# A change to a kernel

A Trainium2 kernel in Tile. Each change is traced through the code before it is run; then its result is given, and at the end why.

## The inputs

From the reference program:

~~~python
D_MODEL = 1024
BATCH = 1
SEQ = 512
DEPTH = 1
PLE_DIM = 256
D_MIX = D_MODEL
D_SSM = D_MIX // 2
SSM_GROUP = 16
N_SSM_GROUPS = D_SSM // SSM_GROUP
SSM_STATE = 64
D_SGU = D_MIX - D_SSM
SGU_CHUNK = 128
N_SGU_HEADS = 4
SGU_HEAD_DIM = D_SGU // N_SGU_HEADS
D_IN = D_SSM + 2 * D_SGU
PEER_HEADS = 8
PEER_NKEYS = 128
PEER_NEXPERTS = PEER_NKEYS * PEER_NKEYS
PEER_TOPK = 16
PEER_HALF = 128
PEER_QDIM = 2 * PEER_HALF
PEER_BLOCK = 128
EPS = 1e-6
kernel_name = "hymba_s5_sgu_peer_block"
_first_inputs = setup_inputs
_narrow_inputs = setup_inputs
~~~

The reference program's inputs, by name, type and shape:

~~~text
x: float32 [1, 512, 1024]
p: float32 [1, 1, 512, 256]
ln_mix_g: float32 [1, 1024]
w_in: float32 [1, 1024, 1536]
s5_a_re: float32 [1, 32, 64]
s5_a_im: float32 [1, 32, 64]
s5_log_dt: float32 [1, 32]
s5_b_re: float32 [1, 32, 64, 16]
s5_b_im: float32 [1, 32, 64, 16]
s5_c_re: float32 [1, 32, 16, 64]
s5_c_im: float32 [1, 32, 16, 64]
s5_d: float32 [1, 512]
glu_w: float32 [1, 512, 512]
glu_b: float32 [1, 512]
sgu_ln_g: float32 [1, 512]
sgu_ln_b: float32 [1, 512]
sgu_ws: float32 [1, 4, 128, 128]
sgu_b: float32 [1, 4, 128]
out_norm_ssm: float32 [1, 512]
out_norm_sgu: float32 [1, 512]
w_out: float32 [1, 1024, 1024]
ln_ffn_g: float32 [1, 1024]
peer_wq: float32 [1, 1024, 2048]
peer_keys: float32 [1, 8, 2, 128, 128]
peer_u: float32 [1, 16384, 1024]
peer_v: float32 [1, 16384, 1024]
ple_norm_g: float32 [1, 1024]
ple_w_gate: float32 [1, 1024, 1024]
ple_w_proj: float32 [1, 256, 1024]
final_g: float32 [1024]
~~~

## The kernel

This version passes the check below. Parts that the changes do not touch are left out, as marked.

~~~python
import math
from contextlib import ExitStack
import concourse.bass as bass
import concourse.tile as tile
from concourse import mybir
from concourse.masks import make_identity
from concourse._compat import with_exitstack
F32 = mybir.dt.float32
F32R = mybir.dt.float32r
BF16 = mybir.dt.bfloat16
I32 = mybir.dt.int32
U32 = mybir.dt.uint32
AF = mybir.ActivationFunctionType
ALU = mybir.AluOpType
AX = mybir.AxisListType
PSUM = bass.MemoryType.PSUM
P = 128
D = 1024
T = 512
NT = T // P
ND = D // P
DS = 512
NF = DS // P
NPAIR = 16
L = 4
NJ = T // L
H = 8
K = 16
NK = 128
EPS = 1e-6
NEG = -3.0e38
MAGIC = 12582912.0
CHAIN0 = 44
NS = 128
TD = T - NS
TC = 32
NDC = TD // TC
RG = 4
NAHEAD = 34
AHEAD = 32
HB = 4
NSC = 12
WB = 3
W8 = 4
BACK = "VVVV"
SCE = "GVVV"
XSE = "VVAV"
RENG = "VVVV"
UEV = "AAAA"
LNE = "VVVG"
WENG = "VGGGVGGGGGGG"
OA = 3
OB = 3
OHE = ("PAVV", "PAVV", "PAVV", "PAVV", "PAVV", "PPVV")
GBEG = 3
GEND = 8
WGE = "VVVVV"
SEND = 6
NEXT = 0
VPRE = 16
PARTS = 4
PRE0 = 10
PRE = 24
PREX = 1
PREY = 1
COLS = {}
# ... lines 67 to 71 left out
NCOL = _o
ROWS = {"ln_g": (0, 512), "ln_b": (512, 512), "ffn": (1024, 1024), "fin": (2048, 1024)}
NROW = 3072
NCAND = 16 + 7 * 8 + 8
class Interleaved:
    def __init__(self, eng):
        self.eng, self.queue = eng, []
    def __getattr__(self, name):
        f = getattr(self.eng, name)
        def issue(*a, **k):
            r = f(*a, **k)
            self.pump(1)
            return r
        return issue
    def pump(self, n=None):
        while self.queue and n != 0:
            self.queue.pop(0)()
            n = None if n is None else n - 1
class Deferred:
    def __init__(self, eng):
        self.eng, self.ops = eng, []
    def __getattr__(self, name):
        f = getattr(self.eng, name)
        return lambda *a, **k: self.ops.append(lambda: f(*a, **k))
    def take(self):
        ops, self.ops = self.ops, []
        return ops
def merged(*lists):
    out = []
    lists = [list(x) for x in lists]
    while any(lists):
        for x in lists:
            if x:
                out.append(x.pop(0))
    return out
@with_exitstack
def tile_hybrid_block(ctx: ExitStack, tc: tile.TileContext, x, p_t, cols_d, rows_d, w_in, s5_b, s5_c, glu_w, ws_t,
                      w_out, wq, keys_t, uv, ut, ple_wg, ple_wp, out, dbg=None):
    nc = tc.nc
    V, S, G, PE = Interleaved(nc.vector), nc.scalar, nc.gpsimd, nc.tensor
    def dump(name, ap):
        if dbg is not None and name in dbg:
            nc.sync.dma_start(dbg[name], ap)
    base = ctx.enter_context(tc.tile_pool(name="base", bufs=1))
    ident = base.tile([P, P], F32, name="ident")
    make_identity(nc, ident)
    cols = base.tile([P, NCOL], F32, name="cols")
    nc.sync.dma_start(cols, cols_d)
    mhalf = base.tile([P, 16], F32, name="mhalf")
    G.memset(mhalf, -0.5)
    ones = base.tile([P, 2], F32, name="ones")
    G.memset(ones, 1.0)
    def col(name, j=0, n=1):
        o, _ = COLS[name]
        return cols[:, o + j:o + j + n]
    def row_tile(pool, name, t=None):
        o, n = ROWS[name]
        if t is None:
            t = pool.tile([P, n], F32, name="row_" + name)
        nc.sync.dma_start(t, bass.AP(tensor=rows_d.tensor, offset=rows_d.offset + o, ap=[[0, P], [1, n]]))
        return t
    small = ctx.enter_context(tc.tile_pool(name="small", bufs=4))
    psums = ExitStack()
    psa, psb = (psums.enter_context(tc.tile_pool(name=n, bufs=4, space=PSUM)) for n in ("psa", "psb"))
    ps = psb
    def pst(name, pool=None):
        return (pool or ps).tile([P, 512], F32, name=name, tag="ps")
    def rstd_of(ss, n, inv):
        r = small.tile([P, n], F32, name="rstd", tag=f"rstd{n}")
        G.tensor_scalar(r, ss, inv, EPS, op0=ALU.mult, op1=ALU.add)
        G.tensor_tensor(r, r, mhalf[:, :n], op=ALU.pow)
        return r
    def mm3(o, lhs, rhs, start, stop):
        (lh, ll), (rh, rl) = lhs, rhs
        PE.matmul(o, lh, rh, start=start, stop=False)
        PE.matmul(o, lh, rl, start=False, stop=False)
        PE.matmul(o, ll, rh, start=False, stop=stop)
    def split_sb(hi, lo, src, eng=None):
        S.copy(hi, src)
        (eng or V).tensor_tensor(lo, src, hi.bitcast(F32), op=ALU.subtract)
    def split_scaled(hi, lo, src, scale):
        S.activation(hi, src, AF.Copy, scale=scale)
        V.scalar_tensor_tensor(lo, src, scale, hi.bitcast(F32), op0=ALU.mult, op1=ALU.subtract)
    def w_load(src, nk, n):
        w = stage.tile([P, nk, n], F32, name="wstage", tag="wstage")
        nc.sync.dma_start(w, src.rearrange("(a p) n -> p a n", p=P))
        return w
    def w_split(w, pool, name, eng, tag=None, bufs=1):
        nk, n = w.shape[1], w.shape[2]
        hi = pool.tile([P, nk, n], F32R, name=name + "h", tag=(tag or name) + "h", bufs=bufs)
        lo = pool.tile([P, nk, n], F32R, name=name + "l", tag=(tag or name) + "l", bufs=bufs)
        split_sb(hi, lo, w, eng)
        return [(hi[:, a, :], lo[:, a, :]) for a in range(nk)]
    def cmul(e, o_re, o_im, ar, ai, br, bi, t1):
        e.tensor_tensor(t1, ai, bi, op=ALU.mult)
        e.tensor_tensor(o_re, ar, br, op=ALU.mult)
        e.tensor_tensor(o_re, o_re, t1, op=ALU.subtract)
        e.tensor_tensor(t1, ai, br, op=ALU.mult)
        e.tensor_tensor(o_im, ar, bi, op=ALU.mult)
        e.tensor_tensor(o_im, o_im, t1, op=ALU.add)
    dpool = ctx.enter_context(tc.tile_pool(name="dram", bufs=1, space=bass.MemoryType.DRAM))
    hsb = base.tile([P, NT, D], F32, name="hsb")
    front = ExitStack()
    fp = front.enter_context(tc.tile_pool(name="front", bufs=1))
    stage = front.enter_context(tc.tile_pool(name="stage", bufs=3))
    s5 = ExitStack()
    sp = s5.enter_context(tc.tile_pool(name="s5", bufs=1, side="right"))
    fw = s5.enter_context(tc.tile_pool(name="fw", bufs=2, side="right"))
    win = ExitStack()
    wp = win.enter_context(tc.tile_pool(name="win", bufs=1))
    wt = win.enter_context(tc.tile_pool(name="wint", bufs=WB))
    ysT = [fp.tile([P, T], F32, name=f"ysT{f}") for f in range(NF)]
    gu_ = fp.tile([P, NT, 512], F32, name="gu")
    gu = [gu_[:, i, :] for i in range(NT)]
    gv = [fp.tile([P, 512], F32, name=f"gv{i}") for i in range(NT)]
    u4 = sp.tile([P, NPAIR, NJ], F32, name="u4")
    for i in range(NT):
        nc.sync.dma_start(hsb[:, i, :], x[i * P:(i + 1) * P, :])
    b_pad = sp.tile([P, 2, NPAIR, 32], F32, name="b_pad")
    c_pad = sp.tile([P, 2, NPAIR, 32], F32, name="c_pad")
    nc.sync.dma_start(b_pad, s5_b)
    nc.sync.dma_start(c_pad, s5_c)
    def w_part(off, c):
        st = w_load(w_in[2 * c * P:(2 * c + 2) * P, off:off + 512], 2, 512)
        return w_split(st, wt, "win", V if WENG[4 * (off // 512) + c] == "V" else G, bufs=WB)
    xss = small.tile([P, NT], F32, name="xss")
# ... lines 198 to 205 left out
    def transpose_split(pool, tiles, gain, name, dest=None):
        n = tiles[0].shape[-1] // P
        res = []
        for c in range(n):
            pt = pst("ptr")
            for i in range(NT):
                PE.transpose(pt[:, i * P:(i + 1) * P], tiles[i][:, c * P:(c + 1) * P], ident)
            if dest:
                hi, lo = dest[c]
            else:
                hi, lo = (pool.tile([P, T], F32R, name=f"{name}{z}{c}") for z in "hl")
            split_scaled(hi, lo, pt, col(gain, c))
            res.append((hi, lo))
        return res
# ... lines 220 to 230 left out
                e = S.copy if UEV[q] == "A" else V.tensor_copy
                e(u4[32 * t:32 * t + 32, f * 4 + q, :], pz[f][32 * q:32 * q + 32, t:T:L])
    pjd = dpool.tile([NT, P, D], F32, name="pjd")
# ... lines 234 to 248 left out
    W = V
    cnt = [0]
    def pt16(name=None):
        cnt[0] += 1
        return sp.tile(pq, F32, name=name or f"s5p{cnt[0]}")
    def g_ts(o, i, s1, s2, op0, op1=None):
        if op1 is None:
            W.tensor_scalar(o, i, s1, None, op0=op0)
        else:
            W.tensor_scalar(o, i, s1, s2, op0=op0, op1=op1)
    def g_tt(o, a, b, op):
        W.tensor_tensor(o, a, b, op=op)
    LN2H, LN2L = 0.693359375, -2.12194440e-4
    def round_(o, i):
        g_ts(o, i, MAGIC, None, ALU.add)
        g_ts(o, o, MAGIC, None, ALU.subtract)
    def exp16(src, name):
        xx, n, r, q = (sp.tile(pq, F32, name=f"e{z}", tag=f"e{z}") for z in "xnrq")
# ... lines 267 to 276 left out
        ni = sp.tile(pq, I32, name="eni", tag="eni")
# ... lines 278 to 306 left out
    qc, qs = pt16(), pt16()
# ... lines 308 to 310 left out
    W.scalar_tensor_tensor(qs, qm, 1.0, t2, op0=ALU.is_equal, op1=ALU.subtract)
    e1c, e1s = pt16(), pt16()
    cmul(W, e1c, e1s, qc, qs, cr, sr, t1)
    pwr = sp.tile([P, NPAIR, L], F32, name="pwr")
    pwi = sp.tile([P, NPAIR, L], F32, name="pwi")
# ... lines 316 to 323 left out
    t3, t4_ = pt16(), pt16()
    def csquare(src):
        o = (pt16(), pt16())
        cmul(W, o[0], o[1], *src, *src, t3)
        g_tt(t3, o[0], o[0], ALU.mult)
        g_tt(t4_, o[1], o[1], ALU.mult)
        g_tt(t3, t3, t4_, ALU.add)
        g_ts(t3, t3, -0.5, 1.5, ALU.mult, ALU.add)
        g_tt(o[0], o[0], t3, ALU.mult)
        g_tt(o[1], o[1], t3, ALU.mult)
        return o
# ... lines 335 to 351 left out
    nci = sp.tile([P, NPAIR, 32], F32, name="nci")
    G.tensor_scalar(nci, c_pad[:, 1], -1.0, None, op0=ALU.mult)
    prr, pri = (sp.tile([P, NPAIR, L - 1], F32, name=f"pr{z}") for z in "ri")
# ... lines 355 to 357 left out
    RR, QQ, WW, TT, PV, GG, HH = {}, {}, {}, {}, {}, {}, {}
    def s5_r(g, e):
        g4 = slice(4 * g, 4 * g + 4)
        rr, ri = (fw.tile([P, 4, L, 32], F32, name=f"rr{z}", bufs=2) for z in "ri")
        t3 = fw.tile([P, 4, L - 1, 32], F32, name="t3")
        one = lambda a: a[:, g4, None].to_broadcast([P, 4, 32])
        cmul(e, rr[:, :, 3, :], ri[:, :, 3, :], one(co_re), one(co_im), b_pad[:, 0, g4, :], b_pad[:, 1, g4, :],
             t3[:, :, 0, :])
        shp = [P, 4, L - 1, 32]
        cmul(e, rr[:, :, 0:3, :], ri[:, :, 0:3, :], prr[:, g4, :, None].to_broadcast(shp),
             pri[:, g4, :, None].to_broadcast(shp), rr[:, :, 3:4, :].to_broadcast(shp),
             ri[:, :, 3:4, :].to_broadcast(shp), t3)
        RR[g] = rr, ri
    def s5_q(g):
        g4 = slice(4 * g, 4 * g + 4)
        qr, nqi = (fw.tile([P, 4, L, 32], F32, name=f"q{z}") for z in "ri")
        tq = fw.tile([P, 4, L, 32], F32, name="tq", bufs=1)
        a_r, a_i = (a[:, g4, :, None].to_broadcast([P, 4, L, 32]) for a in (pwr, pwi))
        c_r, c_i = (a[:, g4, None, :].to_broadcast([P, 4, L, 32]) for a in (c_pad[:, 0], nci))
        G.tensor_tensor(tq, a_i, c_i, op=ALU.mult)
        G.tensor_tensor(qr, a_r, c_r, op=ALU.mult)
        G.tensor_tensor(qr, qr, tq, op=ALU.add)
        G.tensor_tensor(tq, a_i, c_r, op=ALU.mult)
        G.tensor_tensor(nqi, a_r, c_i, op=ALU.mult)
        G.tensor_tensor(nqi, nqi, tq, op=ALU.subtract)
        QQ[g] = qr, nqi
    def s5_par(g):
        rr, ri = RR.pop(g)
        flat = lambda a: a.rearrange("p t c -> p (t c)")
        t4 = fw.tile([P, 4, L, 32], F32, name="t4")
# ... lines 388 to 393 left out
        w4 = [fw.tile([P, 4, P], F32, name=f"w4{z}") for z in "ri"]
        for z, src in enumerate((rr, ri)):
# ... lines 396 to 408 left out
    def s5_pv(g):
        w4 = WW.pop(g)
        pv = [pst("pv") for _ in range(2)]
        for z in range(2):
            for q in range(4):
                PE.matmul(pv[z][:, q * P:(q + 1) * P], w4[z][:, q, :], u4[:, 4 * g + q, :], start=True, stop=True)
        PV[g] = [a.rearrange("p (q j) -> p q j", q=4) for a in pv]
    def s5_scan(g):
# ... lines 417 to 419 left out
        dre, dim_, tm = (fw.tile([P, 4, NJ], F32, name=f"sc{z}", bufs=1) for z in range(3))
        gre, gim = (fw.tile([P, 4, NJ], F32, name=f"sg{z}", bufs=2) for z in range(2))
# ... lines 422 to 436 left out
    def s5_back(g, e):
        gre, gim = GG.pop(g)
        hre, him = (fw.tile([P, 4, NJ], F32, name=f"hs{z}", bufs=1) for z in range(2))
        tm2 = fw.tile([P, 4, NJ], F32, name="tm2", bufs=1)
        cmul(V if e == "V" else G, hre, him, rc[:, 4 * g:4 * g + 4, :], rs[:, 4 * g:4 * g + 4, :], gre, gim, tm2)
        HH[g] = hre, him
    def s5_out(g):
        (qr, nqi), t4, (hre, him) = QQ.pop(g), TT.pop(g), HH.pop(g)
        flat = lambda a: a.rearrange("p t c -> p (t c)")
        py = pst("py")
        for q in range(4):
            o = py[:, q * P:(q + 1) * P]
            PE.matmul(o, flat(t4[:, q]), u4[:, 4 * g + q, :], start=True, stop=False)
            PE.matmul(o, flat(qr[:, q]), hre[:, q, :], start=False, stop=False)
            PE.matmul(o, flat(nqi[:, q]), him[:, q, :], start=False, stop=True)
        for q in range(4):
            for t in range(L):
                S.activation(ysT[g][32 * q:32 * q + 32, t:T:L], py[32 * t:32 * t + 32, q * P:(q + 1) * P], AF.Gelu)
    rc = sp.tile([P, NPAIR, NJ], F32, name="rc")
    rs = sp.tile([P, NPAIR, NJ], F32, name="rs")
# ... lines 457 to 462 left out
    while n < NJ:
        en = es.pop(0)
        tt = fw.tile([P, NPAIR, NJ // 2], F32, name="tt", bufs=1)
# ... lines 466 to 494 left out
    rp_ = late.enter_context(tc.tile_pool(name="late", bufs=1, side="right"))
# ... lines 496 to 498 left out
    for f in range(NF):
        hi = rp_.tile([P, T], F32R, name=f"ysh{f}")
        lo = rp_.tile([P, T], F32R, name=f"ysl{f}")
# ... lines 502 to 504 left out
    for fo in range(NF):
        pg = pst("pg")
# ... lines 507 to 509 left out
        sg = rp_.tile([P, T], F32, name="sg", bufs=2)
        S.activation(sg, pg, AF.Sigmoid, bias=col("glu_b", fo))
        V.tensor_tensor(ysT[fo], ysT[fo], sg, op=ALU.mult)
        hi = rp_.tile([P, T], F32R, name=f"mixh{fo}")
        lo = rp_.tile([P, T], F32R, name=f"mixl{fo}")
        split_scaled(hi, lo, ysT[fo], col("on_ssm", fo))
        mixs.append((hi, lo))
        S.activation(ysT[fo], ysT[fo], AF.Square)
    wo = [w_split(w_load(w_out[c * P:(c + 1) * P, :], 1, D), rp_, f"wos{c}", G if c % 2 else V)[0] for c in range(NF)]
    prs = pst("prs")
    for i in range(NT):
        for f in range(NF):
            PE.matmul(prs[:, 2 * i:2 * i + 2], ysT[f][:, i * P:(i + 1) * P], ones, start=f == 0, stop=f == NF - 1)
    rss = small.tile([P, 2 * NT], F32, name="rss")
    V.tensor_copy(rss, prs[:, 0:2 * NT])
    rss = rstd_of(rss, 2 * NT, 1.0 / DS)
    def out_mm(mix, wo, i, o):
        po = pst("po", psa)
        for c in range(NF):
            mh, ml = mix[c]
            wh, wl = wo[c]
            mm3(po, (mh[:, i * P:(i + 1) * P], ml[:, i * P:(i + 1) * P]),
                (wh[:, o * 512:(o + 1) * 512], wl[:, o * 512:(o + 1) * 512]), c == 0, c == NF - 1)
        return po
    for i in range(NT):
        for o in range(2):
            hs = hsb[:, i, o * 512:(o + 1) * 512]
            V.scalar_tensor_tensor(hs, out_mm(mixs, wo, i, o), rss[:, 2 * i:2 * i + 1], hs, op0=ALU.mult, op1=ALU.add)
    mid = ExitStack()
    mp = mid.enter_context(tc.tile_pool(name="mid", bufs=1))
    mw = mid.enter_context(tc.tile_pool(name="midw", bufs=1))
    def wo_part(c):
        return w_split(w_load(w_out[c * P:(c + 1) * P, :], 1, D), mp, "w8", G if c % 2 else V, bufs=W8)[0]
    ln_g, ln_b = row_tile(mp, "ln_g"), row_tile(mp, "ln_b")
    wsm = mp.tile([P, NF, P], F32, name="wsm")
    nc.sync.dma_start(wsm, ws_t)
    for h in range(NF):
        G.affine_select(wsm[:, h, :], wsm[:, h, :], pattern=[[1, P]], compare_op=ALU.is_ge, fill=0.0, base=0,
                        channel_multiplier=-1)
    def norm_v(i):
        st = small.tile([P, NF, 6], F32, name="bnst")
        mv = small.tile([P, NF, 2], F32, name="bnmv")
# ... lines 552 to 554 left out
        r = small.tile([P, NF], F32, name="lnr")
        G.tensor_scalar(r, mv[:, :, 1], 1.0, EPS, op0=ALU.mult, op1=ALU.add)
        G.tensor_tensor(r, r, mhalf[:, :NF], op=ALU.pow)
        for h in range(NF):
            sl = slice(h * P, (h + 1) * P)
            V.tensor_scalar(gv[i][:, sl], gv[i][:, sl], mv[:, h, 0:1], r[:, h:h + 1], op0=ALU.subtract, op1=ALU.mult)
        (V if LNE[i] == "V" else G).tensor_tensor(gv[i], gv[i], ln_g, op=ALU.mult)
        G.tensor_tensor(gv[i], gv[i], ln_b, op=ALU.add)
    def mix_v(i):
        pm = pst("pm")
        for h in range(NF):
            PE.matmul(pm[:, h * P:(h + 1) * P], wsm[:, h, :], gv[i][:, h * P:(h + 1) * P], start=True, stop=True)
        for h in range(NF):
            sl = slice(h * P, (h + 1) * P)
            V.scalar_tensor_tensor(gu[i][:, sl], pm[:, sl], col("bs", h), gu[i][:, sl], op0=ALU.add, op1=ALU.mult)
        ss = small.tile([P, 1], F32, name="ssg")
        S.activation(gv[i], gu[i], AF.Square, accum_out=ss)
        V.tensor_scalar(gu[i], gu[i], rstd_of(ss, 1, 1.0 / DS), None, op0=ALU.mult)
# ... lines 573 to 577 left out
    hss = small.tile([P, NT], F32, name="hss")
    hr_ = []
    for i in range(NT):
# ... lines 581 to 583 left out
        S.activation(gu_.rearrange("p (z a) n -> p z (a n)", z=2)[:, i % 2], hsb[:, i, :], AF.Square,
                     accum_out=hss[:, i:i + 1])
        hr_.append(rstd_of(hss[:, i:i + 1], 1, 1.0 / D))
    late.close()
    mid.close()
    front.close()
    psums.close()
    ps = ctx.enter_context(tc.tile_pool(name="ps", bufs=6, space=PSUM))
    ps2 = ctx.enter_context(tc.tile_pool(name="ps2", bufs=2, space=PSUM))
    dump("h", hsb)
    ctx.enter_context(tc.manual_schedule())
    peer = ExitStack()
    pp = peer.enter_context(tc.tile_pool(name="peer", bufs=1))
    idx = pp.tile([P, H * K], I32, name="idx")
    gates = [pp.tile([P, H * K], F32, name="gate0")]
    hrow0 = pp.tile([P, D], F32, name="hrow0")
    ub = peer.enter_context(tc.tile_pool(name="ub", bufs=2))
    gab = peer.enter_context(tc.tile_pool(name="gab", bufs=NAHEAD))
    gd = dpool.tile([NDC, P, NK * TC], F32, name="gd")
    ret = ExitStack()
    rp = ret.enter_context(tc.tile_pool(name="ret", bufs=1))
    iota = rp.tile([P, NK], F32, name="iota")
    G.iota(iota, pattern=[[1, NK]], base=0, channel_multiplier=0, allow_small_or_imprecise_dtypes=True)
    qs = ExitStack()
    qp = qs.enter_context(tc.tile_pool(name="qp", bufs=1))
    gates += [qp.tile([P, H * K], F32, name=f"gate{i}") for i in range(1, NT)]
    i12 = [qp.tile([P, 2, H * K], F32, name=f"i12_{i}") for i in range(NT)]
    tops = [qp.tile([P, H, K], F32, name=f"tops{i}") for i in range(NT)]
    number = qp.tile([P, K, K], BF16, name="number")
    V.tensor_copy(number, iota[:, 0:K, None].to_broadcast([P, K, K]))
    qw = qs.enter_context(tc.tile_pool(name="qw", bufs=2))
    rw = qs.enter_context(tc.tile_pool(name="retw", bufs=2))
    ga, BS, QT = {}, {}, {}
    NB = 2 * H + NK
    def b_load(n):
        if n < NB:
            BS[n] = ub.tile([P, ND, P], F32, name="ust", bufs=3)
            nc.sync.dma_start(BS[n], wq[n] if n < 2 * H else ut[n - 2 * H])
    def b_split(n):
        if n < NB:
            hi = ub.tile([P, ND, P], F32R, name="uh")
            lo = ub.tile([P, ND, P], F32R, name="ul")
            split_sb(hi, lo, BS[n], G)
            BS[n] = hi, lo
    def b_mm(n):
        if n >= NB:
            return
        hi, lo = BS.pop(n)
        p_ = pst("pq", ps2)
        t0 = 0 if n < 2 * H else NS
        for c in range(ND):
            mm3(p_[:, 0:T - t0], (hi[:, c, :], lo[:, c, :]), (hn[c][0][:, t0:T], hn[c][1][:, t0:T]), c == 0, c == ND - 1)
        if n < 2 * H:
            QT[n] = qw.tile([P, T], F32, name="qt")
            S.copy(QT[n], p_)
        else:
            ga[n - 2 * H] = gab.tile([P, TD], F32, name="ga")
            S.activation(ga[n - 2 * H], p_[:, 0:TD], AF.Gelu)
    def b_step(n):
        b_load(n + 3)
        b_split(n + 1)
        b_mm(n)
    keys = qw.tile([P, 2 * H, NK], F32, name="keys", bufs=1)
    hp = ExitStack()
    hpool = hp.enter_context(tc.tile_pool(name="hrows", bufs=1))
    hrow = [hrow0] + [hpool.tile([P, D], F32, name=f"hrow{i}") for i in range(1, NT)]
    for n in range(3):
        b_load(n)
    g_ffn = row_tile(hpool, "ffn")
    nc.sync.dma_start(keys, keys_t)
    for i in range(NT):
        V.tensor_scalar(hrow[i], hsb[:, i, :], hr_[i], None, op0=ALU.mult)
    hn4 = [[pp.tile([P, 4, T], F32R, name=f"hn{z}{c}") for z in "hl"] for c in range(2)]
# ... lines 657 to 659 left out
    V.tensor_tensor(hrow0, hrow0, g_ffn, op=ALU.mult)
    hp.close()
    def top16(lists):
        lists = [(v, d, x, rw.tile([P, P], F32, name="scr", bufs=4)[:, 0:x.shape[-1]]) for v, d, x in lists]
        for v, d, x, y in lists:
            V.max(v[:, 0:8], x)
        for v, d, x, y in lists:
            V.match_replace(y, v[:, 0:8], x, NEG)
        for v, d, x, y in lists:
            V.max(v[:, 8:16], y)
        for v, d, x, y in lists:
            V.max_index(d[:, 0:8], v[:, 0:8], x)
        for v, d, x, y in lists:
            V.max_index(d[:, 8:16], v[:, 8:16], y)
    def choose(i, h0, s16, i16, between=None):
        fid = rw.tile([P, 2, HB, K], BF16, name="fid")
        V.tensor_copy(fid, i16.rearrange("p h z k -> p z h k"))
        cand = rw.tile([P, HB, NCAND], F32, name="cand")
        s1, s2 = s16[:, :, 0, :], s16[:, :, 1, :]
        V.tensor_tensor(cand[:, :, 0:16], s2, s1[:, :, 0:1].to_broadcast([P, HB, 16]), op=ALU.add)
        V.tensor_tensor(cand[:, :, 16:72].rearrange("p h (a b) -> p h a b", b=8),
                        s2[:, :, None, 0:8].to_broadcast([P, HB, 7, 8]),
                        s1[:, :, 1:8, None].to_broadcast([P, HB, 7, 8]), op=ALU.add)
        V.tensor_tensor(cand[:, :, 72:80], s1[:, :, 8:16], s2[:, :, 0:1].to_broadcast([P, HB, 8]), op=ALU.add)
        ci = rw.tile([P, HB, K], U32, name="ci")
        top16([(tops[i][:, h0 + h, :], ci[:, h, :], cand[:, h, :]) for h in range(HB)])
        if between:
            between()
        pos, ia, t8 = (rw.tile([P, HB, K], F32, name=n) for n in ("pos", "ia", "t8"))
        iab = rw.tile([P, 2, HB, K], BF16, name="iab")
        V.tensor_copy(pos, ci)
        V.tensor_scalar(ia, pos, -11.5, 0.125, op0=ALU.add, op1=ALU.mult)
        V.tensor_scalar(ia, ia, MAGIC, None, op0=ALU.add)
        V.tensor_scalar(ia, ia, MAGIC, 0.0, op0=ALU.subtract, op1=ALU.max)
        V.scalar_tensor_tensor(ia, pos, -64.0, ia, op0=ALU.add, op1=ALU.max)
        V.tensor_scalar(t8, ia, 8.0, 8.0, op0=ALU.mult, op1=ALU.add)
        V.scalar_tensor_tensor(t8, ia, 16.0, t8, op0=ALU.mult, op1=ALU.min)
        V.scalar_tensor_tensor(t8, ia, 64.0, t8, op0=ALU.add, op1=ALU.min)
        V.tensor_copy(iab[:, 0], ia)
        V.tensor_tensor(iab[:, 1], pos, t8, op=ALU.subtract)
        shp = [P, 2 * HB, K, K]
        flat = lambda a: a.rearrange("p z h k -> p (z h) k")
        oh = rw.tile(shp, BF16, name="oh", bufs=1)
        V.tensor_tensor(oh, number[:, None].to_broadcast(shp), flat(iab)[:, :, None, :].to_broadcast(shp), op=ALU.is_equal)
        V.tensor_tensor(oh, oh, flat(fid)[:, :, :, None].to_broadcast(shp), op=ALU.mult)
        n = K // 2
        while n > 1:
            V.tensor_tensor(oh[:, :, 0:n], oh[:, :, 0:n], oh[:, :, n:2 * n], op=ALU.add)
            n //= 2
        V.tensor_tensor(i12[i][:, :, h0 * K:(h0 + HB) * K].rearrange("p z (h k) -> p z h k", h=HB),
                        oh[:, :, 0].rearrange("p (z h) k -> p z h k", z=2), oh[:, :, 1].rearrange("p (z h) k -> p z h k", z=2),
                        op=ALU.add)
    def softmax_a(i):
        g3 = gates[i].rearrange("p (h k) -> p h k", h=H)
        V.tensor_tensor(g3, tops[i], tops[i][:, :, 0:1].to_broadcast([P, H, K]), op=ALU.subtract)
    def softmax_b(i):
        g3 = gates[i].rearrange("p (h k) -> p h k", h=H)
        zs = small.tile([P, H], F32, name="zs")
        V.tensor_reduce(zs, g3, axis=AX.X, op=ALU.add)
        V.reciprocal(zs, zs)
        V.tensor_tensor(g3, g3, zs[:, :, None].to_broadcast([P, H, K]), op=ALU.mult)
    order = list(range(NS // P, NT)) + list(range(NS // P))
    psc = {}
    b_step(0)
    for blk in range(2 * H):
        b_step(blk + 1)
        h, b = divmod(blk, 2)
        hb = h // HB * HB
        if blk % (2 * HB) == 0:
            s16 = [rw.tile([P, HB, 2, K], F32, name=f"s16_{i}") for i in range(NT)]
            i16 = [rw.tile([P, HB, 2, K], U32, name=f"i16_{i}") for i in range(NT)]
        if b == 0:
            psc = [pst("psc") for _ in range(NT)]
        qt = QT.pop(blk)
        for i in range(NT):
            PE.matmul(psc[i][:, b * P:(b + 1) * P], qt[:, i * P:(i + 1) * P], keys[:, blk, :], start=True, stop=True)
        if b == 1:
            scs = {}
            for i in order:
                scs[i] = qw.tile([P, 2, P], F32, name="sc", bufs=NSC)
                S.copy(scs[i].rearrange("p a b -> p (a b)"), psc[i][:, 0:2 * P])
            for i in order:
                top16([(s16[i][:, h - hb, a, :], i16[i][:, h - hb, a, :], scs[i][:, a, :]) for a in range(2)])
            if hb == 0 and h == HB - 1:
                first = [(i, hb, s16[i], i16[i]) for i in order]
            elif hb:
                choose(*first.pop(0))
    done = 1
    def ahead(upto):
        nonlocal done
        while done < upto:
            b_step(2 * H + done)
            done += 1
    ahead(PRE0)
    for n, i in enumerate(order):
        choose(i, hb, s16[i], i16[i], lambda: softmax_a(i))
        ahead(PRE0 + (n + 1) * (PRE - PRE0) // NT)
    for i in order:
        S.activation(gates[i], gates[i], AF.Exp)
    ahead(PRE + PREX)
    for i in order:
        softmax_b(i)
    V.scalar_tensor_tensor(idx, i12[0][:, 0], float(NK), i12[0][:, 1], op0=ALU.mult, op1=ALU.add)
    def slots(i):
        trp = pst("trp")
        for z, src in enumerate((i12[i][:, 0], i12[i][:, 1], gates[i])):
            PE.transpose(trp[:, z * P:(z + 1) * P], src, ident)
        tr = rp.tile([P, 3, P], F32, name=f"tr{i}")
        S.copy(tr.rearrange("p a b -> p (a b)"), trp[:, 0:3 * P])
        return tr
    trs = {i: slots(i) for i in range(NS // P, NT)}
    qs.close()
    lp = ExitStack()
    vg = lp.enter_context(tc.tile_pool(name="vg", bufs=2, side="right"))
    VS, AS, GS, GR = {}, {}, {}, {}
    def v_load(r):
        st = vg.tile([P, D], F32, name="vst")
        nc.sync.dma_start(st, uv[r * P:(r + 1) * P, D:])
        VS[r] = st
    def g_load(r, n=NDC):
        if r % RG == 0:
            gr = vg.tile([P, NDC, RG, TC], F32, name="gread")
            nc.sync.dma_start(gr[:, 0:n].rearrange("p c r t -> p c (r t)"),
                              gd[0:n, :, r * TC:(r + RG) * TC].rearrange("c p n -> p c n"))
            GR[r // RG] = gr
    gs = ExitStack()
    gw = gs.enter_context(tc.tile_pool(name="gw", bufs=2))
    steps = [(i, c, t0) for i in range(NS // P, NT) for c in range(P // TC) for t0 in range(0, TC, 4)]
    OH = {}
    def one_hots(n):
        i, c, t0 = steps[n]
        t = c * TC + t0
        o2 = gw.tile([P, 4, NK], F32, name="o2", bufs=OB)
        V.tensor_tensor(o2, iota[:, None, :].to_broadcast([P, 4, NK]),
                        trs[i][:, 1, t:t + 4, None].to_broadcast([P, 4, NK]), op=ALU.is_equal)
        o1 = []
        for a, e in enumerate(OHE[n % len(OHE)]):
            i1, g = trs[i][:, 0, t + a:t + a + 1], trs[i][:, 2, t + a:t + a + 1]
            o1.append(gw.tile([P, NK], F32, name="o1" + e, bufs={"A": OB, "P": OB + 2, "V": 2 * OB}[e]))
            if e == "A":
                S.activation(o1[a], iota, AF.Abs, bias=i1, scale=-1.0)
                S.activation(o1[a], o1[a], AF.Relu, bias=g, scale=-2.0)
            else:
                (V if e == "V" else G).tensor_scalar(o1[a], iota, i1, g, op0=ALU.is_equal, op1=ALU.mult)
        OH[n] = o1, o2
    for n in range(OA):
        one_hots(n)
    ahead(PRE + PREX + PREY)
    for n, (i, c, t0) in enumerate(steps):
        if n + OA < len(steps):
            one_hots(n + OA)
        if n == len(steps) - VPRE:
            v_load(0)
            v_load(1)
        if t0 == 0:
            stg = gw.tile([P, NK, TC], F32, name="stg")
        pg = pst("pgm")
        o1, o2 = OH.pop(n)
        for a in range(4):
            PE.matmul(pg[:, a * P:(a + 1) * P], o2[:, a], o1[a], start=True, stop=True)
        S.copy(stg[:, :, t0:t0 + 4].rearrange("p r t -> p t r"), pg.rearrange("p (t r) -> p t r", t=4))
        if n == len(steps) - 1:
            V.tensor_copy(GR[0][:, NDC - 1], stg[:, 0:RG, :])
        if t0 + 4 == TC:
            parts = PARTS if n == len(steps) - 1 else 1
            for z in range(parts):
                sl = slice(z * NK // parts, (z + 1) * NK // parts)
                nc.sync.dma_start(gd[(i * P - NS) // TC + c, :, sl.start * TC:sl.stop * TC],
                                  stg[:, sl].rearrange("p r t -> p (r t)"))
            if n == len(steps) - 1 - TC // 4:
                g_load(0, NDC - 1)
        ahead(PRE + PREX + PREY + (n + 1) * (AHEAD - PRE - PREX - PREY) // len(steps))
    gs.close()
    ret.close()
    vb = lp.enter_context(tc.tile_pool(name="vb", bufs=2, reuse_waits="tile"))
    gp = lp.enter_context(tc.tile_pool(name="gath", bufs=3, reuse_waits="tile"))
    sg_ = lp.enter_context(tc.tile_pool(name="sparse", bufs=1, reuse_waits="tile"))
    y0 = sg_.tile([P, D], F32, name="y0", tag="y0")
    dots, act = (sg_.tile([P, H * K], F32, name=n) for n in ("dots", "act"))
    yp = [[pst("yp") for o in range(2)] for i in range(TD // P)]
    def gather(r):
        gt = gp.tile([P, 2 * D], F32, name="g")
        G.indirect_dma_start(out=gt, out_offset=None, in_=uv,
                             in_offset=bass.IndirectOffsetOnAxis(ap=idx[:, r:r + 1], axis=0))
        GS[r] = gt
    def v_split(r):
        st = VS[r]
        vh = vb.tile([P, D], F32R, name="vh")
        vl = vb.tile([P, D], F32R, name="vl")
        split_sb(vh, vl, st, V)
        VS[r] = vh, vl
    def a_split(r):
        a_ = ga.pop(r)
        a3 = a_.rearrange("p (c t) -> p c t", c=NDC)
        V.tensor_tensor(a3, a3, GR[r // RG][:, :, r % RG, :], op=ALU.mult)
        ah = vb.tile([P, TD], F32R, name="ah")
        al = vb.tile([P, TD], F32R, name="al")
        split_sb(ah, al, a_, V)
        AS[r] = ah, al
    def y_mm(r):
        ah, al = AS.pop(r)
        vh, vl = VS.pop(r)
        for i in range(TD // P):
            for o in range(2):
                sl, so = slice(i * P, (i + 1) * P), slice(o * 512, (o + 1) * 512)
                mm3(yp[i][o], (ah[:, sl], al[:, sl]), (vh[:, so], vl[:, so]), r == 0, r == NK - 1)
    def dot_step(k):
        V.scalar_tensor_tensor(GS[k][:, 0:D], GS[k][:, 0:D], 1.0, hrow0, op0=ALU.mult, op1=ALU.mult, accum_out=dots[:, k:k + 1])
    def act_step(k, n):
        S.activation(act[:, k:k + n], dots[:, k:k + n], AF.Gelu)
        V.tensor_tensor(act[:, k:k + n], act[:, k:k + n], gates[0][:, k:k + n], op=ALU.mult)
    def y_step(k):
        t = GS.pop(k)
        if k == 0:
            V.tensor_scalar(y0, t[:, D:], act[:, 0:1], None, op0=ALU.mult)
        else:
            V.scalar_tensor_tensor(y0, t[:, D:], act[:, k:k + 1], y0, op0=ALU.mult, op1=ALU.add)
    WG, PJ, hr_t = {}, {}, {}
    def wg_load(c):
        BS[NB + c] = ub.tile([P, ND, P], F32, name="ust", bufs=3).rearrange("p a b -> p (a b)")
        nc.sync.dma_start(BS[NB + c], ple_wg[c * P:(c + 1) * P, :])
    def wg_split(c, eng):
        eng = {"V": V, "G": G}[eng]
        if c < 2:
            hi, lo = (ub.tile([P, ND, P], F32R, name=z).rearrange("p a b -> p (a b)") for z in ("uh", "ul"))
        elif c == 5:
            hi = vg.tile([P, NDC * RG * TC], F32R, name="gread")[:, 0:D]
            lo = sg_.tile([P, D], F32R, name="wg5l", tag="y0")
        elif c < 5:
            g2 = gp.tile([P, 2 * D], F32R, name="g")
            hi, lo = g2[:, 0:D], g2[:, D:]
        else:
            hi, lo = (vb.tile([P, D], F32R, name=z) for z in ("vh", "vl"))
        w = BS.pop(NB + c)
        if eng is G:
            S.activation(w, w, AF.Copy, scale=col("ple", c))
            split_sb(hi, lo, w, G)
        else:
            split_scaled(hi, lo, w, col("ple", c))
        WG[c] = hi, lo
    def t_rows(i, c, pool=None):
        pt = pst("ptr", pool)
        for a in range(4):
            PE.transpose(pt[:, a * P:(a + 1) * P], hsb[:, i, (4 * c + a) * P:(4 * c + a + 1) * P], ident)
        hi, lo = (a[:, :, i * P:(i + 1) * P] for a in hn4[c])
        split_sb(hi, lo, pt.rearrange("p (a t) -> p a t", a=4))
    def t_norm(i):
        ss = small.tile([P, 1], F32, name="sst")
        junk = vg.tile([P, D], F32, name="vst")
        S.activation(junk, hsb[:, i, :], AF.Square, accum_out=ss)
        hr_t[i] = rstd_of(ss, 1, 1.0 / D)
    def t_gate(i, o, pool=None):
        sl = slice(o * 512, (o + 1) * 512)
        pg = pst("pg", pool)
        for c in range(ND):
            hh, hl = hn[c]
            wh, wl = WG[c]
            mm3(pg, (hh[:, i * P:(i + 1) * P], hl[:, i * P:(i + 1) * P]), (wh[:, sl], wl[:, sl]), c == 0, c == ND - 1)
        return pg
    def pj_load(i):
        PJ[i] = ub.tile([P, ND, P], F32, name="ust", bufs=3).rearrange("p a b -> p (a b)")
        nc.sync.dma_start(PJ[i], pjd[i])
    def t_out(i, pgs):
        pj = PJ.pop(i)
        ss = small.tile([P, 2], F32, name="ssf")
        for o in range(2):
            hs, pjo = (a[:, o * 512:(o + 1) * 512] for a in (hsb[:, i, :], pj))
            sg = vg.tile([P, D], F32, name="vst")[:, 0:512]
            S.activation(sg, pgs[o], AF.Sigmoid, scale=hr_t[i])
            V.tensor_tensor(sg, sg, pjo, op=ALU.mult)
            V.tensor_tensor(hs, hs, sg, op=ALU.add)
# ... lines 931 to 933 left out
        r = small.tile([P, 1], F32, name="rstd", tag="rstd1")
# ... lines 935 to 1014 left out
_INS = ["x", "p_t", "cols", "rows", "w_in", "s5_b", "s5_c", "glu_w", "ws_t", "w_out", "wq", "keys_t", "uv", "ut", "ple_wg",
# ... lines 1016 to 1019 left out
    def colw(a):
        return a.reshape(-1, P).T
    def state(a):
        return a.reshape(NPAIR, 2, 64).transpose(1, 2, 0).reshape(P, NPAIR)
# ... lines 1024 to 1031 left out
    def pad(re, im):
        a = np.zeros((2, 64, 2, NPAIR, 2, 16), re.dtype)
        for k, m in enumerate((re, im)):
            m = m.reshape(NPAIR, 2, 64, 16)
            for g in range(2):
                a[g, :, k, :, g, :] = m[:, g].transpose(1, 0, 2)
        return a.reshape(P, 2, NPAIR, 32)
# ... lines 1039 to 1050 left out
def kernel(**inputs):
# ... lines 1052 to 1059 left out
    for name in _INS:
        a = lay[name]
        arrays[f"in_{name}"] = a
        args.append(nc.dram_tensor(f"in_{name}", a.shape, _mybir.dt.from_np(a.dtype), kind="ExternalInput").ap())
    args.append(nc.dram_tensor("out_0", (T, D), F32, kind="ExternalOutput").ap())
# ... lines 1065 to 1069 left out
~~~

## The check

Each version is built for the chip and then run in the instruction-level simulator with its race detector on. The run must end, and the outputs must be finite and agree with the reference within bounds. A version can fail by a data race, a semaphore race, a deadlock, NaN or inf, wrong values, a read of memory that it has not written, or a refusal by the build. The simulator fills memory that was never written with NaN and refuses most reads of bytes that still belong to an earlier tile. Tile gives a tile its slot at its first write; tiles of one tag take their slots in the order in which the code first writes them, while other ready work may be reordered; a deadlock over slots is found when the kernel is built. The race detector takes semaphore waits and drains, with what follows from them, as order. Queue order serves between TensorE's matmuls and transposes, except in the row-tile case below; on another engine it does not order a compute instruction's write after an earlier compute instruction's read, whatever the distance. It also counts as data races, when nothing orders them, two engines on one PSUM bank and 32-partition quadrant, reads included; two matmuls from different row tiles of one tiling mode into one bank and quadrant; and two Pool instructions in which different Q7 cores both read or both write the same 16 partitions, the cores being counted from each operand's start partition. A wait on an engine's compute instruction covers its earlier compute instructions. Most reads of SBUF or PSUM bytes last written under another tensor's name are refused, padding included.

## Change 1, to the kernel above

~~~diff
--- before.py
+++ after.py
@@ -1,3 +1,4 @@
+import itertools
 import math
 from contextlib import ExitStack
 import concourse.bass as bass
@@ -51,18 +52,23 @@
 WENG = "VGGGVGGGGGGG"
 OA = 3
 OB = 3
-OHE = ("PAVV", "PAVV", "PAVV", "PAVV", "PAVV", "PPVV")
+OHE2 = ("PAVV", "PAVV", "PAVV", "PAVV", "PAVV", "PPVV")
 GBEG = 3
+OHE = ("PAPA",)
 GEND = 8
 WGE = "VVVVV"
 SEND = 6
 NEXT = 0
 VPRE = 16
-PARTS = 4
-PRE0 = 10
-PRE = 24
+PRE0 = 7
 PREX = 1
-PREY = 1
+PRE = 22
+NQ1 = 26
+PUMP = 6
+OBA = 3
+OBP = 4
+OBV = 3
+REST = (2,), (3, 0)
 COLS = {}
 _o = 0
 for _n, _w in (("ln_mix", 8), ("ln_ffn", 8), ("ple", 8), ("glu_b", 4), ("on_ssm", 4), ("on_sgu", 4),
@@ -605,14 +611,15 @@
     iota = rp.tile([P, NK], F32, name="iota")
     G.iota(iota, pattern=[[1, NK]], base=0, channel_multiplier=0, allow_small_or_imprecise_dtypes=True)
     qs = ExitStack()
-    qp = qs.enter_context(tc.tile_pool(name="qp", bufs=1))
+    qp = qs.enter_context(tc.tile_pool(name="qp", bufs=1, side="right"))
     gates += [qp.tile([P, H * K], F32, name=f"gate{i}") for i in range(1, NT)]
     i12 = [qp.tile([P, 2, H * K], F32, name=f"i12_{i}") for i in range(NT)]
     tops = [qp.tile([P, H, K], F32, name=f"tops{i}") for i in range(NT)]
     number = qp.tile([P, K, K], BF16, name="number")
     V.tensor_copy(number, iota[:, 0:K, None].to_broadcast([P, K, K]))
-    qw = qs.enter_context(tc.tile_pool(name="qw", bufs=2))
-    rw = qs.enter_context(tc.tile_pool(name="retw", bufs=2))
+    rw = qs.enter_context(tc.tile_pool(name="retw", bufs=2, side="right"))
+    qws = ExitStack()
+    qw = qws.enter_context(tc.tile_pool(name="qw", bufs=2))
     ga, BS, QT = {}, {}, {}
     NB = 2 * H + NK
     def b_load(n):
@@ -659,65 +666,112 @@
     transpose_split(None, hrow, "ln_ffn", None, dest=hn)
     V.tensor_tensor(hrow0, hrow0, g_ffn, op=ALU.mult)
     hp.close()
+    def run(gen, n=None):
+        while n != 0 and next(gen, gen) is not gen:
+            n = None if n is None else n - 1
     def top16(lists):
         lists = [(v, d, x, rw.tile([P, P], F32, name="scr", bufs=4)[:, 0:x.shape[-1]]) for v, d, x in lists]
         for v, d, x, y in lists:
             V.max(v[:, 0:8], x)
+            yield
         for v, d, x, y in lists:
             V.match_replace(y, v[:, 0:8], x, NEG)
+            yield
         for v, d, x, y in lists:
             V.max(v[:, 8:16], y)
+            yield
         for v, d, x, y in lists:
             V.max_index(d[:, 0:8], v[:, 0:8], x)
+            yield
         for v, d, x, y in lists:
             V.max_index(d[:, 8:16], v[:, 8:16], y)
-    def choose(i, h0, s16, i16, between=None):
-        fid = rw.tile([P, 2, HB, K], BF16, name="fid")
+            yield
+    def choose(i, h0, s16, i16):
+        fid = rw.tile([P, 2, HB, K], BF16, name="fid", bufs=1)
         V.tensor_copy(fid, i16.rearrange("p h z k -> p z h k"))
-        cand = rw.tile([P, HB, NCAND], F32, name="cand")
+        yield
+        cand = rw.tile([P, HB, NCAND], F32, name="cand", bufs=1)
         s1, s2 = s16[:, :, 0, :], s16[:, :, 1, :]
         V.tensor_tensor(cand[:, :, 0:16], s2, s1[:, :, 0:1].to_broadcast([P, HB, 16]), op=ALU.add)
+        yield
         V.tensor_tensor(cand[:, :, 16:72].rearrange("p h (a b) -> p h a b", b=8),
                         s2[:, :, None, 0:8].to_broadcast([P, HB, 7, 8]),
                         s1[:, :, 1:8, None].to_broadcast([P, HB, 7, 8]), op=ALU.add)
+        yield
         V.tensor_tensor(cand[:, :, 72:80], s1[:, :, 8:16], s2[:, :, 0:1].to_broadcast([P, HB, 8]), op=ALU.add)
-        ci = rw.tile([P, HB, K], U32, name="ci")
-        top16([(tops[i][:, h0 + h, :], ci[:, h, :], cand[:, h, :]) for h in range(HB)])
-        if between:
-            between()
-        pos, ia, t8 = (rw.tile([P, HB, K], F32, name=n) for n in ("pos", "ia", "t8"))
-        iab = rw.tile([P, 2, HB, K], BF16, name="iab")
+        yield
+        ci = rw.tile([P, HB, K], U32, name="ci", bufs=1)
+        yield from top16([(tops[i][:, h0 + h, :], ci[:, h, :], cand[:, h, :]) for h in range(HB)])
+        pos, ia, t8 = (rw.tile([P, HB, K], F32, name=n, bufs=1) for n in ("pos", "ia", "t8"))
+        iab = rw.tile([P, 2, HB, K], BF16, name="iab", bufs=1)
         V.tensor_copy(pos, ci)
+        yield
         V.tensor_scalar(ia, pos, -11.5, 0.125, op0=ALU.add, op1=ALU.mult)
+        yield
         V.tensor_scalar(ia, ia, MAGIC, None, op0=ALU.add)
+        yield
         V.tensor_scalar(ia, ia, MAGIC, 0.0, op0=ALU.subtract, op1=ALU.max)
+        yield
         V.scalar_tensor_tensor(ia, pos, -64.0, ia, op0=ALU.add, op1=ALU.max)
+        yield
         V.tensor_scalar(t8, ia, 8.0, 8.0, op0=ALU.mult, op1=ALU.add)
+        yield
         V.scalar_tensor_tensor(t8, ia, 16.0, t8, op0=ALU.mult, op1=ALU.min)
+        yield
         V.scalar_tensor_tensor(t8, ia, 64.0, t8, op0=ALU.add, op1=ALU.min)
+        yield
         V.tensor_copy(iab[:, 0], ia)
+        yield
         V.tensor_tensor(iab[:, 1], pos, t8, op=ALU.subtract)
+        yield
         shp = [P, 2 * HB, K, K]
         flat = lambda a: a.rearrange("p z h k -> p (z h) k")
         oh = rw.tile(shp, BF16, name="oh", bufs=1)
         V.tensor_tensor(oh, number[:, None].to_broadcast(shp), flat(iab)[:, :, None, :].to_broadcast(shp), op=ALU.is_equal)
+        yield
         V.tensor_tensor(oh, oh, flat(fid)[:, :, :, None].to_broadcast(shp), op=ALU.mult)
+        yield
         n = K // 2
         while n > 1:
             V.tensor_tensor(oh[:, :, 0:n], oh[:, :, 0:n], oh[:, :, n:2 * n], op=ALU.add)
+            yield
             n //= 2
         V.tensor_tensor(i12[i][:, :, h0 * K:(h0 + HB) * K].rearrange("p z (h k) -> p z h k", h=HB),
                         oh[:, :, 0].rearrange("p (z h) k -> p z h k", z=2), oh[:, :, 1].rearrange("p (z h) k -> p z h k", z=2),
                         op=ALU.add)
-    def softmax_a(i):
-        g3 = gates[i].rearrange("p (h k) -> p h k", h=H)
-        V.tensor_tensor(g3, tops[i], tops[i][:, :, 0:1].to_broadcast([P, H, K]), op=ALU.subtract)
-    def softmax_b(i):
-        g3 = gates[i].rearrange("p (h k) -> p h k", h=H)
-        zs = small.tile([P, H], F32, name="zs")
-        V.tensor_reduce(zs, g3, axis=AX.X, op=ALU.add)
-        V.reciprocal(zs, zs)
-        V.tensor_tensor(g3, g3, zs[:, :, None].to_broadcast([P, H, K]), op=ALU.mult)
+        yield
+    def softmax(tiles):
+        for i in tiles:
+            S.activation(gates[i], gates[i], AF.Exp)
+        for i in tiles:
+            g3 = gates[i].rearrange("p (h k) -> p h k", h=H)
+            zs = small.tile([P, H], F32, name="zs")
+            V.tensor_reduce(zs, g3, axis=AX.X, op=ALU.add)
+            yield
+            V.reciprocal(zs, zs)
+            yield
+            V.tensor_tensor(g3, g3, zs[:, :, None].to_broadcast([P, H, K]), op=ALU.mult)
+            yield
+    trs = {}
+    def slots(i):
+        trp = pst("trp")
+        for z, src in enumerate((i12[i][:, 0], i12[i][:, 1], gates[i])):
+            PE.transpose(trp[:, z * P:(z + 1) * P], src, ident)
+        trs[i] = rp.tile([P, 3, P], F32, name=f"tr{i}")
+        S.copy(trs[i].rearrange("p a b -> p (a b)"), trp[:, 0:3 * P])
+    def pick(tiles):
+        for i in tiles:
+            yield from choose(i, hb, s16[i], i16[i])
+            g3 = gates[i].rearrange("p (h k) -> p h k", h=H)
+            V.tensor_tensor(g3, tops[i], tops[i][:, :, 0:1].to_broadcast([P, H, K]), op=ALU.subtract)
+            yield
+        yield from softmax(tiles)
+        for i in tiles:
+            if i * P >= NS:
+                slots(i)
+            else:
+                V.scalar_tensor_tensor(idx, i12[0][:, 0], float(NK), i12[0][:, 1], op0=ALU.mult, op1=ALU.add)
+                yield
     order = list(range(NS // P, NT)) + list(range(NS // P))
     psc = {}
     b_step(0)
@@ -739,35 +793,68 @@
                 scs[i] = qw.tile([P, 2, P], F32, name="sc", bufs=NSC)
                 S.copy(scs[i].rearrange("p a b -> p (a b)"), psc[i][:, 0:2 * P])
             for i in order:
-                top16([(s16[i][:, h - hb, a, :], i16[i][:, h - hb, a, :], scs[i][:, a, :]) for a in range(2)])
+                run(top16([(s16[i][:, h - hb, a, :], i16[i][:, h - hb, a, :], scs[i][:, a, :]) for a in range(2)]))
             if hb == 0 and h == HB - 1:
                 first = [(i, hb, s16[i], i16[i]) for i in order]
             elif hb:
-                choose(*first.pop(0))
+                run(choose(*first.pop(0)))
     done = 1
     def ahead(upto):
         nonlocal done
         while done < upto:
             b_step(2 * H + done)
             done += 1
+    qws.close()
+    first = pick(order[:1])
     ahead(PRE0)
-    for n, i in enumerate(order):
-        choose(i, hb, s16[i], i16[i], lambda: softmax_a(i))
-        ahead(PRE0 + (n + 1) * (PRE - PRE0) // NT)
-    for i in order:
-        S.activation(gates[i], gates[i], AF.Exp)
-    ahead(PRE + PREX)
-    for i in order:
-        softmax_b(i)
-    V.scalar_tensor_tensor(idx, i12[0][:, 0], float(NK), i12[0][:, 1], op0=ALU.mult, op1=ALU.add)
-    def slots(i):
-        trp = pst("trp")
-        for z, src in enumerate((i12[i][:, 0], i12[i][:, 1], gates[i])):
-            PE.transpose(trp[:, z * P:(z + 1) * P], src, ident)
-        tr = rp.tile([P, 3, P], F32, name=f"tr{i}")
-        S.copy(tr.rearrange("p a b -> p (a b)"), trp[:, 0:3 * P])
-        return tr
-    trs = {i: slots(i) for i in range(NS // P, NT)}
+    run(first)
+    rest = itertools.chain(*(pick(z) for z in REST))
+    gs = ExitStack()
+    gw = gs.enter_context(tc.tile_pool(name="gw", bufs=2))
+    steps = [(i, c, t0) for i in range(NS // P, NT) for c in range(P // TC) for t0 in range(0, TC, 4)]
+    OH = {}
+    def one_hots(n):
+        i, c, t0 = steps[n]
+        t = c * TC + t0
+        tr = trs[i]
+        o2 = gw.tile([P, 4, NK], F32, name="o2", bufs=OB)
+        V.tensor_tensor(o2, iota[:, None, :].to_broadcast([P, 4, NK]),
+                        tr[:, 1, t:t + 4, None].to_broadcast([P, 4, NK]), op=ALU.is_equal)
+        o1 = []
+        pat = OHE if n < NQ1 else OHE2
+        for a, e in enumerate(pat[n % len(pat)]):
+            i1, g = tr[:, 0, t + a:t + a + 1], tr[:, 2, t + a:t + a + 1]
+            o1.append(gw.tile([P, NK], F32, name="o1" + e, bufs={"A": OBA, "P": OBP, "V": OBV}[e]))
+            if e == "A":
+                S.activation(o1[a], iota, AF.Abs, bias=i1, scale=-1.0)
+                S.activation(o1[a], o1[a], AF.Relu, bias=g, scale=-2.0)
+            else:
+                (V if e == "V" else G).tensor_scalar(o1[a], iota, i1, g, op0=ALU.is_equal, op1=ALU.mult)
+        OH[n] = o1, o2
+    def quad(n):
+        nonlocal stg
+        i, c, t0 = steps[n]
+        if t0 == 0:
+            stg = gw.tile([P, NK, TC], F32, name="stg")
+        pg = pst("pgm")
+        o1, o2 = OH.pop(n)
+        for a in range(4):
+            PE.matmul(pg[:, a * P:(a + 1) * P], o2[:, a], o1[a], start=True, stop=True)
+        S.copy(stg[:, :, t0:t0 + 4].rearrange("p r t -> p t r"), pg.rearrange("p (t r) -> p t r", t=4))
+        if n == len(steps) - 1:
+            V.tensor_copy(GR[0][:, NDC - 1], stg[:, 0:RG, :])
+        if t0 + 4 == TC:
+            nc.sync.dma_start(gd[(i * P - NS) // TC + c], stg.rearrange("p r t -> p (r t)"))
+    stg = None
+    for n in range(OA):
+        one_hots(n)
+    ahead(PRE0 + PREX)
+    for n in range(NQ1):
+        one_hots(n + OA)
+        quad(n)
+        run(rest, PUMP)
+        ahead(PRE0 + PREX + (n + 1) * (PRE - PRE0 - PREX) // NQ1)
+    run(rest)
     qs.close()
     lp = ExitStack()
     vg = lp.enter_context(tc.tile_pool(name="vg", bufs=2, side="right"))
@@ -782,53 +869,16 @@
             nc.sync.dma_start(gr[:, 0:n].rearrange("p c r t -> p c (r t)"),
                               gd[0:n, :, r * TC:(r + RG) * TC].rearrange("c p n -> p c n"))
             GR[r // RG] = gr
-    gs = ExitStack()
-    gw = gs.enter_context(tc.tile_pool(name="gw", bufs=2))
-    steps = [(i, c, t0) for i in range(NS // P, NT) for c in range(P // TC) for t0 in range(0, TC, 4)]
-    OH = {}
-    def one_hots(n):
-        i, c, t0 = steps[n]
-        t = c * TC + t0
-        o2 = gw.tile([P, 4, NK], F32, name="o2", bufs=OB)
-        V.tensor_tensor(o2, iota[:, None, :].to_broadcast([P, 4, NK]),
-                        trs[i][:, 1, t:t + 4, None].to_broadcast([P, 4, NK]), op=ALU.is_equal)
-        o1 = []
-        for a, e in enumerate(OHE[n % len(OHE)]):
-            i1, g = trs[i][:, 0, t + a:t + a + 1], trs[i][:, 2, t + a:t + a + 1]
-            o1.append(gw.tile([P, NK], F32, name="o1" + e, bufs={"A": OB, "P": OB + 2, "V": 2 * OB}[e]))
-            if e == "A":
-                S.activation(o1[a], iota, AF.Abs, bias=i1, scale=-1.0)
-                S.activation(o1[a], o1[a], AF.Relu, bias=g, scale=-2.0)
-            else:
-                (V if e == "V" else G).tensor_scalar(o1[a], iota, i1, g, op0=ALU.is_equal, op1=ALU.mult)
-        OH[n] = o1, o2
-    for n in range(OA):
-        one_hots(n)
-    ahead(PRE + PREX + PREY)
-    for n, (i, c, t0) in enumerate(steps):
+    for n in range(NQ1, len(steps)):
         if n + OA < len(steps):
             one_hots(n + OA)
         if n == len(steps) - VPRE:
             v_load(0)
             v_load(1)
-        if t0 == 0:
-            stg = gw.tile([P, NK, TC], F32, name="stg")
-        pg = pst("pgm")
-        o1, o2 = OH.pop(n)
-        for a in range(4):
-            PE.matmul(pg[:, a * P:(a + 1) * P], o2[:, a], o1[a], start=True, stop=True)
-        S.copy(stg[:, :, t0:t0 + 4].rearrange("p r t -> p t r"), pg.rearrange("p (t r) -> p t r", t=4))
-        if n == len(steps) - 1:
-            V.tensor_copy(GR[0][:, NDC - 1], stg[:, 0:RG, :])
-        if t0 + 4 == TC:
-            parts = PARTS if n == len(steps) - 1 else 1
-            for z in range(parts):
-                sl = slice(z * NK // parts, (z + 1) * NK // parts)
-                nc.sync.dma_start(gd[(i * P - NS) // TC + c, :, sl.start * TC:sl.stop * TC],
-                                  stg[:, sl].rearrange("p r t -> p (r t)"))
-            if n == len(steps) - 1 - TC // 4:
-                g_load(0, NDC - 1)
-        ahead(PRE + PREX + PREY + (n + 1) * (AHEAD - PRE - PREX - PREY) // len(steps))
+        quad(n)
+        if n == len(steps) - 1 - TC // 4:
+            g_load(0, NDC - 1)
+        ahead(PRE + (n + 1 - NQ1) * (AHEAD - PRE) // (len(steps) - NQ1))
     gs.close()
     ret.close()
     vb = lp.enter_context(tc.tile_pool(name="vb", bufs=2, reuse_waits="tile"))
~~~

### Trace

1. Hunks in order.
 - Constants: OHE becomes ("PAPA",), the old pattern becomes OHE2, PARTS and PREY go, PRE0=7, PRE=22, NQ1=26, PUMP=6, OBA=3, OBP=4, OBV=3, REST=((2,),(3,0)).
 - Pools: qp and retw move to the right side; qw gets its own stack qws.
 - top16 and choose become generators; fid, cand, ci, pos, ia, t8 and iab go to bufs=1; softmax, slots and pick are new.
 - The score loop wraps its calls in `run(...)`.
 - After it: qws closes, tile 1 is picked whole, gw opens early, one_hots and quad become functions, and 26 quads run with `run(rest, PUMP)` between them.
 - The later loop starts at NQ1; the split of the last gd store is gone.

2. Names. Does `nonlocal stg` bind? `stg = None` is in the enclosing function, so it does. pick reads hb, s16 and i16 after the score loop: hb=4 there, and s16 and i16 are the second half's. `run` stops because `next(gen, gen) is not gen` turns false on exhaustion. Closed.

3. Pool nesting. On the left: rp, then qw, then hpool; hpool closes, qws closes, gw opens over rp, gs closes, ret closes. On the right: qp, retw, closed by qs.close(), then vg. Each side is a stack. A full SBUF sum cannot be formed, since left-out lines hold tiles; qw's 12 sc slots and keys are gone before gw opens.

4. trs before use. steps has 3*4*8 = 96 entries, 32 per tile. In the first loop the highest one_hots index is 25+3 = 28, below 32, so only trs[1] is read, set by `run(first)`. `run(rest)` then sets trs[2] and trs[3] before one_hots(32). Closed by `pick(order[:1])`, with order = [1,2,3,0].

5. bufs=1 in choose. Each choose finishes before the next starts, all on V; scr has 4 slots and lists of at most 4. One slot makes V's next first write follow V's last read, with a wait Tile supplies. No slot is needed twice within one choose.

6. gd. The store now covers a whole [P, NK*TC] row per chunk. g_load(0, NDC-1) is traced after quad(87), whose chunk 10 is the last of the 11 it reads; the last chunk comes from `V.tensor_copy(GR[0][:, NDC - 1], stg[:, 0:RG, :])`. The same bytes are written before being read.

7. The o1 slots. Does the lookahead still fit? one_hots(n+3) is traced before quad(n), so four steps are outstanding. Before the change "PAVV" took one A tile a step from 3 slots, so A of step n+3 reused the slot of step n, freed by quad(n); the 2 V tiles a step from 6 slots likewise waited only on quad(n). Everything ahead of quad(n) on PE preceded that wait, so it closed.

8. Now "PAPA" takes two A tiles a step from OBA=3. Number them: step s has tiles 2s+1 and 2s+2. Tile 2s+2 takes the slot of tile 2s-1, the first A of step s-1. So the second A of one_hots(n+3) cannot be written until quad(n+2) has read its first A. P tiles with 4 slots wait two steps back: P of one_hots(n+3) waits for quad(n+1).

9. Start-up. On ScalarE: A1 to A3 are free, A4 and A5 wait on quad(0), A6 on quad(1), A8 on quad(2). On PE, before quad(0) stands b_mm(2H+7), whose split was in the previous b_step. Before quad(2) stand quad(0), quad(1) and b_mm(2H+8); that split's `S.copy` came before A7, and its G subtraction waits behind P5 and P6, freed by quad(0). quad(2) needs A5 and A6, both ahead of A8. The pgm banks: quads 0 to 2 hold 3 of 6. Start-up goes through, provided nothing on PE before quad(n+2) needs a ScalarE instruction standing after one_hots(n+3).

10. Does something break that proviso? The interleaved work is `run(rest, PUMP)`. Count yields for pick((2,)): fid 1, cand 3 (4), top16 of 4 lists 20 (24), pos 1 (25), ia, t8 and iab nine (34), oh two (36), halvings for n=8,4,2 three (39), i12 one (40), the subtraction one (41). Advance 42 issues `S.activation(gates[i], gates[i], AF.Exp)` and the reduce; 43 and 44 the reciprocal and product; 45 issues slots(2). Six advances a trip: trip 6 holds 37 to 42, trip 7 holds 43 to 48. So Exp is in trip 6 and slots(2) in trip 7.

11. Queues around trips 6 and 7. ScalarE in code order: one_hots(9) with A19 and A20, copy of quad(6), then Exp of gates[2]. A20 waits for tile 17, first A of step 8, read by quad(8). PE in code order: quad(6), quad(7), `PE.transpose(trp[:, z * P:(z + 1) * P], src, ident)` with src = gates[2], then quad(8). The transpose needs the normalised gates[2], hence Exp, which stands behind A20; A20 needs quad(8), which stands behind the transpose. That is a cycle. A free slot elsewhere does not help: tiles 17, 18 (step 8) and 19 (step 9) fill all three.

12. A second cycle, in b_step. `ahead` reaches 8 + (n+1)*14//26: 14 at n=11 and 15 at n=12. b_mm(2H+14) in trip 12 needs the split traced in trip 11, whose `S.copy` stands after one_hots(14). Its tile A30 takes the slot of A27, read by quad(13). PE reaches quad(13) only after b_mm(2H+14). Again a cycle, independent of the first.

13. Does reordering dissolve them? This region stands under `ctx.enter_context(tc.manual_schedule())`, which by its name keeps each engine's stream as written; the code's hand interleaving (ahead, pump, run) fits that. The engines' queues are strict FIFO for ScalarE, and the Trainium skill says PE matmuls start in program order. If the scheduler instead let Exp or the split's copy pass a tile waiting for a slot, both cycles would vanish; the printed lines do not settle it.

14. Remaining places. After NQ1, OHE2 uses V tiles from OBV=3, two a step, so V too waits for quad(n+2); the splits' subtractions stay on G there. PSUM: trp and pgm share the six ps slots with Tile's waits. ACT Abs/Relu operands are SBUF with [P,1] bias, legal. G.tensor_scalar reads SBUF only.

15. Weighing. No race, misread or wrong value came out of the steps. The first fault met is the slot cycle over o1A at trips 6 and 7, certain if each engine keeps code order, followed by the one at trips 11 to 13. The forecast is a deadlock over slots, found when the kernel is built; the remaining doubt is how strictly the manual schedule holds each engine's order.

Verdict before the run: it deadlocks (chance of passing: 23 in 100).

### Result

The version deadlocked.

~~~text
DeadlockException: Deadlock detected!
Tile o1A_4221 (needed by I-4222, InstActivation from kernel.py::829) is waiting for a slot of tag 'o1A' (without tag= or offset=, a tile's tag is its name) of pool 'gw' (bufs=3); all of that tag's slots are held by o1A_4158, o1A_4163, o1A_4216.
Tile o1P_4240 (needed by I-4241, InstTensorScalarPtr from kernel.py::832) is waiting for a slot of tag 'o1P' (without tag= or offset=, a tile's tag is its name) of pool 'gw' (bufs=4); all of that tag's slots are held by o1P_4156, o1P_4161, o1P_4214, o1P_4219.
If the tiles on a line above must be live at the same time, raise bufs= for their tag or give some of them another tag.
  line 1115, in kernel: with _tile.TileContext(nc) as tc:
~~~

## Trying a fix

Step 11: o1A_4221 is A20; o1A_4158, 4163 and 4216 are tiles 17 to 19. o1P_4240, the first P of one_hots(10), waits behind the same stall. A fourth A slot moves A20's wait to quad(7), ahead of the transpose; step 12's cycle opens likewise.

~~~diff
--- before.py
+++ after.py
@@ -66,7 +66,7 @@
 NQ1 = 26
 PUMP = 6
-OBA = 3
+OBA = 4
 OBP = 4
-OBV = 3
+OBV = 2
 REST = (2,), (3, 0)
 COLS = {}
~~~

With four A slots one_hots(n+3) waits for quad(n+1). Exp falls in trips 6 and 21, slots in 7 and 22, and each split precedes its b_mm by a trip, so both cycles open. OBV drops to 2 because SBUF looks nearly full, keeping ten o1 tiles. V then waits for quad(n+2), as its second tile already did; rest ends by trip 22, before that wait. Left-out lines and SBUF remain the doubt. Chance of passing: 83 in 100.

The patched version passed the check.

The pass bears out that the waits close with a fourth A slot; the patched version was not run on a chip. It cures the fault for the check. `OBV = 2` was not tested alone: that SBUF needs it is a guess that rests on left-out lines. It gives up one V slot, so some lookahead. One A a step in `OHE`, not tried, could be another place if the tag that takes the other tile has slots enough, at the cost of the new pattern.

## Why change 1 failed

The deciding rule is that a tile which finds every slot of its tag held must wait, so slots divided by tiles a step bound how far ahead an engine may go. It comes from the slot pool and from each engine's fixed order. Before the change, mostly one A a step over three slots waited for `quad(n)`, already free of later work.

On a chip. The build stops while the instructions are being ordered, so no program exists and nothing reaches a chip.

The trace in hindsight. Steps 8, 10 and 11 decided it: the slot arithmetic, the 41 yields before Exp, and the cycle at trips 6 and 7. Recounted, these hold.

Step 1 is false in calling `slots` new: it stood in the code before, and the change moves it and makes it store into `trs`. It is false too in saying that `one_hots` becomes a function: it was one before, and only `quad` is made out of the loop's body. Step 4 is false in crediting the later `run(rest)` with `trs[2]` and `trs[3]`: by step 10's count `run(rest, PUMP)` issues `slots(2)` in trip 7, and the same count puts `slots(3)` at advance 133, in trip 22. Its conclusion stands, since both come before `one_hots(32)`.

Step 7 is false in "took one A tile a step": the sixth entry, "PPVV", takes no A and two P, so for three steps after it A of step n+3 reuses a slot freed by `quad(n-1)`.

Step 12's second cycle recounts correctly, but was not reached. The patched version lacks it: with four slots A30 reuses tile 26, freed by `quad(12)`, which stands ahead of `b_mm(2H+14)`.

Step 13 guessed from the name `manual_schedule`; the result settles that the build did not reorder its way out. Step 3 left the space sum open because of left-out lines; the pass shows that ten `o1` slots fit, not that eleven would not.

To carry over. When a change alters how many tiles of one tag each step takes, how many slots the tag has, or what work is interleaved with the steps, divide the slots by the tiles a step and compare with the lookahead. If a tile must wait for a step beyond the current one, list what stands behind it on its own engine and what the freeing step's engine must do first.
